# A change to a kernel

A Trainium2 kernel in Tile. Each change is traced through the code before it is run; then its result is given, and at the end why.

## The inputs

From the reference program:

~~~python
D_MODEL = 1024
BATCH = 1
SEQ = 512
DEPTH = 1
GRID_W = 64
CTX_LEN = 256
HEAD_DIM = 64
A_HEADS = 8
A_KV_HEADS = 2
A_GROUP = A_HEADS // A_KV_HEADS
A_WIDTH = A_HEADS * HEAD_DIM
B_HEADS = 4
B_V_DIM = 2 * HEAD_DIM
B_WIDTH = B_HEADS * B_V_DIM
N_BRANCH = 2
A_Q_COLS = A_HEADS * HEAD_DIM
A_KV_COLS = A_KV_HEADS * HEAD_DIM
B_QK_COLS = B_HEADS * 2 * HEAD_DIM
IN_SPLIT = [A_Q_COLS, A_KV_COLS, A_KV_COLS, B_QK_COLS, B_QK_COLS, B_WIDTH, D_MODEL, D_MODEL]
IN_COLS = sum(IN_SPLIT)
IN_OFFSETS = [int(v) for v in np.cumsum(IN_SPLIT)[:-1]]
ROPE_THETA = 10000.0
AXIS_PAIRS = HEAD_DIM // 4
Q_BLOCK = 128
N_EXPERTS = 32
TOP_K = 4
D_EXPERT = D_MODEL
SWIGLU_LIMIT = 7.0
SWIGLU_ALPHA = 1.702
MOE_BLOCK = 128
N_MOD = 6
EPS = 1e-6
SUBLN_EPS = 1e-5
kernel_name = "hybrid_gqa_diffattn_moe_dit_block"
~~~

The reference program's inputs, by name, type and shape:

~~~text
x: float32 [1, 512, 1024]
c: float32 [1, 1024]
ctx: float32 [1, 256, 1024]
c_ctx: float32 [1024]
w_ada: float32 [1, 1024, 6144]
b_ada: float32 [1, 6144]
norm_attn: float32 [1, 1024]
w_in: float32 [1, 1024, 4352]
q_norm_a: float32 [1, 64]
k_norm_a: float32 [1, 64]
q_norm_b: float32 [1, 64]
k_norm_b: float32 [1, 64]
lambda_q1: float32 [1, 64]
lambda_k1: float32 [1, 64]
lambda_q2: float32 [1, 64]
lambda_k2: float32 [1, 64]
subln_b: float32 [1, 128]
w_oa: float32 [1, 512, 1024]
w_ob: float32 [1, 512, 1024]
w_out: float32 [1, 1024, 1024]
norm_mlp: float32 [1, 1024]
router_w: float32 [1, 1024, 32]
router_b: float32 [1, 32]
w_gate: float32 [1, 32, 1024, 1024]
b_gate: float32 [1, 32, 1024]
w_up: float32 [1, 32, 1024, 1024]
b_up: float32 [1, 32, 1024]
w_down: float32 [1, 32, 1024, 1024]
b_down: float32 [1, 32, 1024]
~~~

## The kernel

This version passes the check below. Parts that the changes do not touch are left out, as marked.

~~~python
import math
from contextlib import ExitStack
import concourse.bass as bass
import concourse.tile as tile
from concourse import mybir
from concourse._compat import with_exitstack
FT = mybir.dt.float32
FR = mybir.dt.float32r
BF = mybir.dt.bfloat16
I32 = mybir.dt.int32
AF = mybir.ActivationFunctionType
OP = mybir.AluOpType
AX = mybir.AxisListType.X
PSUM = bass.MemoryType.PSUM
DRAM = bass.MemoryType.DRAM
T, TC, D, E = 512, 256, 1024, 32
NK = D // 128
HD = 64
EPS, SUBLN_EPS = 1e-6, 1e-5
LAM_INIT = 0.2
LIMIT, ALPHA = 7.0, 1.702
G_MAX = LIMIT / (1.0 + math.exp(-ALPHA * LIMIT))
QA, KA, VA, QB, KB, VB, GA, GB = 0, 512, 640, 768, 1280, 1792, 2304, 3328
# ... lines 24 to 29 left out
):
    nc = tc.nc
    PE, ACT, DVE, POOL, SP = nc.tensor, nc.scalar, nc.vector, nc.gpsimd, nc.sync
# ... lines 33 to 35 left out
    dram = ctx.enter_context(tc.tile_pool(name="dram", bufs=1, space=DRAM))
    h2d = dram.tile([T, D], FT, name="h2d")
    const = ctx.enter_context(tc.tile_pool(name="const", bufs=1))
    def open_pool(name, side=None, space=None, stack=None):
        s = stack if stack is not None else ctx
        kw = {}
        if side:
            kw["side"] = side
        if space:
            kw["space"] = space
        return s.enter_context(tc.tile_pool(name=name, bufs=1, **kw))
    def mm(o, l, r, start, stop):
        PE.matmul(o, l, r, start=start, stop=stop)
    def rep(ap, n):
        return ap[:, None, :].to_broadcast([ap.shape[0], n, ap.shape[1]])
    def col(ap, n):
        return ap[:, :, None].to_broadcast([ap.shape[0], ap.shape[1], n])
    marks = const.tile([128, 2, 128], FT, name="marks")
    SP.dma_start(marks, marks_in.rearrange("p (a q) -> p a q", a=2))
    ident = marks[:, 0]
    identr = const.tile([128, 128], FR, name="identr")
    DVE.tensor_copy(identr, ident)
    before = const.tile([128, 128], BF, name="before")
    DVE.tensor_copy(before, marks[:, 1])
    ones_b = const.tile([128, 128], BF, name="ones_b")
    DVE.memset(ones_b, 1.0)
    ones_f = const.tile([128, 128], FT, name="ones_f")
    DVE.memset(ones_f, 1.0)
    iota_e = const.tile([128, E], FT, name="iota_e")
    POOL.iota(iota_e, pattern=[[1, E]], base=0, channel_multiplier=0, allow_small_or_imprecise_dtypes=True)
    slots1 = const.tile([128, 128], FT, name="slots1")
    POOL.iota(slots1, pattern=[[1, 128]], base=1, channel_multiplier=0, allow_small_or_imprecise_dtypes=True)
    aux = const.tile([128, 4, 2, E], FT, name="aux")
    POOL.iota(aux[:, :, 0], pattern=[[128, 4], [0, E]], base=-T, channel_multiplier=1,
              allow_small_or_imprecise_dtypes=True)
    rkm = const.tile([128, 4, E], FT, name="rkm")
    Wov = const.tile([128, 4, E], FT, name="Wov")
    ones_e = const.tile([128, E], FT, name="ones_e")
    DVE.memset(ones_e, 1.0)
    cmax = const.tile([128, 1], I32, name="cmax")
    sil = const.tile([128, NK, 2], FT, name="sil")
# ... lines 77 to 79 left out
    wp = open_pool("wp", "left", stack=wst)
    acc = [gv.tile([128, D], FT, name=f"acc{j}") for j in range(2)]
    right = ExitStack()
    base = open_pool("base", "right", stack=right)
    gA = [base.tile([128, 4, T], FT, name=f"g{j}") for j in range(2)]
    yA = base.tile([128, 4, T], FT, name="y")
    rsq = base.tile([128, 4, 16], FT, name="rsq")
    gsub = base.tile([128, 1], FT, name="gsub")
    nlam = base.tile([128, 1], FT, name="nlam")
    cp = open_pool("cp", "right", stack=right)
    cTH = cp.tile([128, NK, TC], FR, name="cH")
    cTL = cp.tile([128, NK, TC], FR, name="cL")
    hst = ExitStack()
    hp = open_pool("hp", "right", stack=hst)
    hTH = hp.tile([128, NK, T], FR, name="hTH")
    hraw = [hp.tile([128, T], FT, name=f"l{k}") for k in range(NK)]
    rst = ExitStack()
    rop = open_pool("rop", "right", stack=rst)
    rope = rop.tile([128, 4, 2, 4, HD], FT, name="rope")
    gains = rop.tile([128, 4, HD], FT, name="gains")
    def load_raw(ap, a, b):
        raw = wp.tile([128, a, b], FT, name="wraw", bufs=3)
        SP.dma_start(raw, ap)
        return raw
    def split_w(raw, sub=None):
        a, b = raw.shape[1], raw.shape[2]
        h = wp.tile([128, a, b], FR, name="wh", bufs=4)
        l = wp.tile([128, a, b], FR, name="wl", bufs=4)
        ACT.copy(h, raw)
        (sub or DVE).tensor_sub(l, raw, h)
        return h, l
    def load_w(ap, a, b, sub=None):
        return split_w(load_raw(ap, a, b), sub)
    def rsqrt(pool, v, y, n, bufs=2):
        t = pool.tile([128, n], FT, name=f"rs_t{n}", bufs=bufs)
        DVE.tensor_scalar(y.bitcast(I32), v.bitcast(I32), 1, None, op0=OP.logical_shift_right)
        DVE.tensor_scalar(y.bitcast(I32), y.bitcast(I32), -1.0, float(0x5F3759DF), op0=OP.mult, op1=OP.add)
        for _ in range(3):
            DVE.scalar_tensor_tensor(t, y, -0.5, y, op0=OP.mult, op1=OP.mult)
            DVE.tensor_mul(t, t, v)
            DVE.scalar_tensor_tensor(y, t, 1.5, y, op0=OP.add, op1=OP.mult)
    start, pst = ExitStack(), ExitStack()
    sp = open_pool("sp", "left", stack=start)
    ps = open_pool("ps0", space=PSUM, stack=pst)
    cr = sp.tile([41, 128], FT, name="cr")
    SP.dma_start(cr, rows_in)
    chans = sp.tile([128, 8, HD], FT, name="h32", bufs=2)
    ACT.dma_start(chans, chans_in.to_broadcast([128, 8 * HD]).rearrange("p (j d) -> p j d", d=HD))
    rt = sp.tile([128, 2, 4, HD], FT, name="h32", bufs=2)
    ACT.dma_start(rt, rope_in.rearrange("p (a i d) -> p a i d", a=2, i=4))
    DVE.tensor_copy(gains, chans[:, 0:4])
    xin = sp.tile([128, 4, D], FT, name="xin")
    cin = sp.tile([128, 2, D], FT, name="cin")
    p_cols = ps.tile([128, 64], FT, name="pc", bufs=1)
    PE.transpose(p_cols[:, :41], cr, ident[:41, :41])
    cols = sp.tile([128, 41], FT, name="cols")
# ... lines 136 to 139 left out
    ACT.activation(s2, cc, AF.Tanh, scale=0.5)
    DVE.tensor_scalar(s2, s2, 0.5, 0.5, op0=OP.mult, op1=OP.add)
    DVE.tensor_mul(s2, s2, cc)
    sil4 = sp.tile([128, NK, 4], FT, name="sil4")
    DVE.memset(sil4, 0.0)
    silr = sp.tile([128, NK, 4], FR, name="silr")
# ... lines 146 to 149 left out
    ms = sp.tile([128, 8], FT, name="ms")
    rr = sp.tile([128, 8], FT, name="rr")
    def normalized(src, nt, o):
        v, r = ms[:, o:o + nt], rr[:, o:o + nt]
        junk = sp.tile([128, D], FT, name="junk", bufs=1)
        for i in range(nt):
            ACT.activation(junk, src[:, i], AF.Square, scale=1.0 / 32.0, accum_out=v[:, i:i + 1])
        DVE.tensor_scalar(v, v, EPS, None, op0=OP.add)
        rsqrt(sp, v, r, nt)
        for i in range(nt):
            DVE.tensor_scalar(src[:, i], src[:, i], r[:, i:i + 1], None, op0=OP.mult)
    le = sp.tile([128, 2], FT, name="le")
    lp = sp.tile([128, 2, HD], FT, name="lp")
    for a in range(2):
        DVE.tensor_mul(lp[:, a], chans[:, 4 + 2 * a], chans[:, 5 + 2 * a])
    DVE.reduce_sum(le, lp, axis=AX)
    ACT.activation(le, le, AF.Exp)
    DVE.tensor_sub(nlam, le[:, 1:2], le[:, 0:1])
    DVE.tensor_scalar(nlam, nlam, LAM_INIT, None, op0=OP.subtract)
# ... lines 169 to 175 left out
    def channels(ps, src, nt, k, dst, bufs):
        p = ps.tile([128, 4, 128], FT, name="ptr", bufs=bufs)
        for i in range(nt):
            PE.transpose(p[:, i], src[:, i, k * 128:(k + 1) * 128], ident)
        ACT.copy(dst, p[:, :nt].rearrange("p i t -> p (i t)"))
    p_mod = ps.tile([128, 4, 512], FT, name="pmod")
    p_mc = ps.tile([128, 16, 4], FT, name="pc", bufs=1)
    md = sp.tile([128, 16, 2], FT, name="md")
    def columns(hf):
        modr = sp.tile([4, 2, 512], FT, name="junk", bufs=1)
        for n in (2 * hf, 2 * hf + 1):
            (ACT.copy if n % 2 else DVE.tensor_copy)(modr[:, n % 2], p_mod[0:4, n])
            for j in range(4 * n, 4 * n + 4):
                PE.transpose(p_mc[:, j], modr[:, n % 2, (j % 4) * 128:(j % 4 + 1) * 128], ident[:4, :4])
        js = slice(8 * hf, 8 * hf + 8)
        pairs = p_mc[:, js].rearrange("p j (w a) -> p j w a", a=2)
        DVE.tensor_add(md[:, js], pairs[:, :, :, 0], col(cols[:, 24 + 8 * hf:32 + 8 * hf], 2))
        DVE.tensor_add(md[:, js], md[:, js], pairs[:, :, :, 1])
    for hf in range(2):
        for k in range(NK):
            w = w_ada[k * 128:(k + 1) * 128, hf * D:(hf + 1) * D].rearrange("p (o d) -> p o d", o=1)
            if k % 2:
                raw = sp.tile([128, 1, D], FT, name="araw", bufs=4)
# ... lines 199 to 217 left out
    def group_aps(c0, width):
        return [w_in[kc * 256:(kc + 1) * 256, c0:c0 + width].rearrange("(a p) c -> p a c", p=128) for kc in range(4)]
    def load_group(c0, width):
        return [load_w(ap, 2, width) for ap in group_aps(c0, width)]
# ... lines 222 to 225 left out
    Ac = sp.tile([128, NK, 2], FT, name="Ac")
    DVE.scalar_tensor_tensor(Ac, md[:, 8:16], 1.0, col(cols[:, 16:24], 2), op0=OP.add, op1=OP.mult)
    pst.close()
    def modulated(raw, k, w, H, L):
        n = raw.shape[1]
        h = sp.tile([128, 512], FT, name="h32", bufs=2)
        ACT.activation(H, raw, AF.Identity, bias=Bc[:, k, w:w + 1], scale=Ac[:, k, w:w + 1])
        POOL.tensor_scalar(h[:, :n], raw, Ac[:, k, w:w + 1], Bc[:, k, w:w + 1], op0=OP.mult, op1=OP.add)
        DVE.tensor_sub(L(), h[:, :n], H)
    hTL = []
    def low(k):
        hTL.append(hp.tile([128, T], FR, name=f"l{k}"))
        return hTL[k]
    def rows(i, k):
        if i < 4:
            return hTH[:, k, i * 128:(i + 1) * 128], hTL[k][:, i * 128:(i + 1) * 128]
        return cTH[:, k, (i - 4) * 128:(i - 3) * 128], cTL[:, k, (i - 4) * 128:(i - 3) * 128]
    def product3(p, h, l, wh, wl, first, last):
        mm(p, h, wh, first, False)
        mm(p, h, wl, False, False)
        mm(p, l, wh, False, last)
    def product3g(p, wh, wl, h, l, first, last):
        mm(p, wh, h, first, False)
        mm(p, wl, h, False, False)
        mm(p, wh, l, False, last)
    late = []
    def flush(n=0):
        while len(late) > n:
            late.pop(0)()
    def row_product(p, ws, width, i, ks):
        for k in ks:
            wh, wl = ws[k // 2][0][:, k % 2], ws[k // 2][1][:, k % 2]
            h, l = rows(i, k)
            product3(p[:, :width], h, l, wh, wl, k == 0, k == NK - 1)
    def project(ps, ws, width, tiles, done, lag=1, then=None):
        out = None
        for i in tiles:
            p = ps.tile([128, 512], FT, name="pp", bufs=6)
            row_product(p, ws, width, i, range(NK))
            if i == tiles[-1] and then:
                out = then()
            late.append(done(i, p))
            flush(lag)
        return out
    def qk_post(pp, p, nh, j, i, is_q, bufs=2):
        n = nh * HD
        src = p[:, :n]
        sq = pp.tile([128, 512], FT, name="sq", bufs=bufs)
        ACT.activation(sq[:, :n], src, AF.Square, scale=0.125)
        v = pp.tile([128, nh], FT, name=f"v{nh}", bufs=2)
        DVE.reduce_sum(v, sq[:, :n].rearrange("p (h d) -> p h d", d=HD), axis=AX)
        DVE.tensor_scalar(v, v, EPS, None, op0=OP.add)
        r = pp.tile([128, nh], FT, name=f"y{nh}", bufs=2)
        rsqrt(pp, v, r, nh)
        s3 = src.rearrange("p (h d) -> p h d", d=HD)
        o = pp.tile([128, 512], FT, name="qr", bufs=2)
# ... lines 282 to 292 left out
        S = rope[:, j, 1, i].rearrange("p (d two) -> p d two", two=2)
# ... lines 294 to 298 left out
    def split2(dst, src):
        ACT.copy(dst[:, :, 0], src)
        POOL.tensor_sub(dst[:, :, 1], src, dst[:, :, 0])
    def heads_transposed(ps, src, dst, i):
        for hh in range(2):
            pt = ps.tile([128, 4, 128], FR, name="ptr", bufs=2)
            for h in range(4):
                PE.transpose(pt[:, h], src[:, 4 * hh + h].rearrange("p a d -> p (a d)"), identr)
            ACT.copy(dst[:, 4 * hh:4 * hh + 4, i * 128:(i + 1) * 128], pt)
    pj = ExitStack()
    ps = open_pool("psA", space=PSUM, stack=pj)
    p_kva = [ps.tile([128, 512], FT, name="pp", bufs=6) for _ in range(6)]
    w_kva = []
    for kc in range(4):
# ... lines 313 to 317 left out
        if kc == 1:
            normalized(cin, 2, 4)
            craw = sp.tile([128, NK, TC], FT, name="xin")
# ... lines 321 to 329 left out
    QTA = [base.tile([128, 4, T], FR, name=f"g{2 + j}") for j in range(2)]
    KHA = ap_.tile([128, 2, T + TC], FR, name="KHA")
    KLA = ap_.tile([128, 2, T + TC], FR, name="KLA")
    VAs = ap_.tile([128, 6, 2, 128], FR, name="VAs")
    pp = open_pool("pp", "right", stack=pj)
    def qa_done(i, p):
        o = qk_post(pp, p, 8, 0, i, True)
        q2 = pp.tile([128, 8, 2, HD], FR, name="q2", bufs=2)
        split2(q2, o)
        def pe():
            for hh in range(2):
                pt = ps.tile([128, 4, 128], FR, name="ptr", bufs=2)
                for h in range(4):
                    PE.transpose(pt[:, h], q2[:, 4 * hh + h].rearrange("p a d -> p (a d)"), identr)
                ACT.copy(QTA[hh][:, :, i * 128:(i + 1) * 128], pt)
        return pe
    def kva_done(i, p):
# ... lines 347 to 351 left out
        k2 = pp.tile([128, 2, 2, 2, HD], FR, name="k2", bufs=4)
        ACT.copy(k2[:, 0], o4)
        POOL.tensor_sub(k2[:, 1], o4, k2[:, 0])
        def pe():
            pt = ps.tile([128, 2, 2, 128], FR, name="ptr", bufs=2)
            for hl in range(2):
                for h in range(2):
                    PE.transpose(pt[:, hl, h], k2[:, hl, h].rearrange("p a d -> p (a d)"), identr)
            ACT.copy(KHA[:, :, i * 128:(i + 1) * 128], pt[:, 0])
            ACT.copy(KLA[:, :, i * 128:(i + 1) * 128], pt[:, 1])
        return pe
    w_qa = load_group(QA, 512)
    for i in range(3):
        late.append(kva_done(i, p_kva[i]))
    for i in range(4):
        p = ps.tile([128, 512], FT, name="pp", bufs=6)
        row_product(p, w_qa, 512, i, range(NK))
        flush(max(3 - i, 1))
        if i < 3:
            late.append(kva_done(3 + i, p_kva[3 + i]))
        late.append(qa_done(i, p))
    at = ExitStack()
    def gate_raws(c0, m):
        return load_raw(w_in[:, c0 + m * 128:c0 + (m + 1) * 128].rearrange("(k p) c -> p k c", p=128), NK, 128)
    def gates(alloc, c0, dst, sub):
        nxt = split_w(gate_raws(c0, 0), sub)
        for m in range(NK):
            wh, wl = nxt
            p = alloc(m)
            for k in range(NK):
# ... lines 382 to 384 left out
                if k == NK - 1:
                    ACT.activation(dst[m // 4][:, m % 4], p, AF.Tanh, scale=0.5)
                if k % 2:
                    yield
    fill = gates(lambda m: ps.tile([128, T], FT, name="pp", bufs=6) if m == 0 else ps.tile([128, T], FT, name="pg", bufs=1),
                 GA, gA, POOL)
    for _ in range(3):
        next(fill)
    flush()
    next(fill)
    pj.close()
    tp = open_pool("tp", "right", stack=at)
    ps = open_pool("psB", space=PSUM, stack=at)
    def scores(ps, tp, q_of, kh, kl, rs, P, sm):
        S = ps.tile([128, 768], FT, name="S", bufs=2, padded_shape=[128, 1024])
        for n0, n1 in ((0, 512), (512, 768)):
            mm(S[:, n0:n1], q_of[0], kh[:, n0:n1], True, False)
            mm(S[:, n0:n1], q_of[1], kl[:, n0:n1], False, True)
        mx = tp.tile([128, 1], FT, name="mx", bufs=4)
        DVE.reduce_max(mx, S, axis=AX)
        nb = tp.tile([128, 1], FT, name="nb", bufs=4)
        DVE.tensor_scalar(nb, mx, rs, -1.0, op0=OP.mult, op1=OP.mult)
        ACT.activation(P, S, AF.Exp, bias=nb, scale=rs, accum_out=sm)
    def p_transposed(ps, Ps, kp):
        pt = ps.tile([128, 2, 256], FT, name="pt", bufs=2)
        for a in range(2):
            for qi in range(2):
                kt = 2 * kp + a
                PE.transpose(pt[:, a, qi * 128:(qi + 1) * 128], Ps[qi][:, kt * 128:(kt + 1) * 128], ident)
        return pt
    class UnitA:
        def __init__(self, qp, h):
            self.qp, self.h, self.kv, self.P, self.t = qp, h, h // 4, [], []
        def scores(self, qi):
            i, h = self.qp * 2 + qi, self.h
            P = tp.tile([128, 768], FT, name="P", bufs=6)
            sm = tp.tile([128, 1], FT, name="sm", bufs=4)
            qT = QTA[h // 4][:, h % 4, i * 128:(i + 1) * 128]
            scores(ps, tp, (qT, qT), KHA[:, self.kv], KLA[:, self.kv], rsq[:, i, h:h + 1], P, sm)
            r = tp.tile([128, 1], FT, name="r", bufs=4)
            DVE.reciprocal(r, sm)
            ACT.activation(P, P, AF.Copy, scale=r)
            self.P.append(P)
        def transpose(self, kp):
            pt = p_transposed(ps, self.P, kp)
            H = tp.tile([128, 2, 256], FR, name="ptH", bufs=3)
            L = tp.tile([128, 2, 256], FR, name="ptL", bufs=3)
            ACT.copy(H, pt)
            DVE.tensor_sub(L, pt, H)
            self.t.append((H, L))
        def values(self, kp):
            if kp == 0:
                self.yp = ps.tile([128, 256], FT, name="yp", bufs=1, padded_shape=[128, 512])
            H, L = self.t[kp]
            for a in range(2):
                kt = 2 * kp + a
                mm(self.yp, VAs[:, kt, self.kv], H[:, a], kt == 0, False)
                mm(self.yp, VAs[:, kt, self.kv], L[:, a], False, kt == 5)
        def end(self):
            tmp = tp.tile([64, 256], FT, name="ytmp", bufs=2)
            ACT.copy(tmp, self.yp[64:128])
            o = (self.h % 2) * 64
            DVE.tensor_add(yA[o:o + 64, self.h // 2, self.qp * 256:(self.qp + 1) * 256], self.yp[0:64], tmp)
# ... lines 448 to 469 left out
    a_stack.close()
    b_stack = ExitStack()
    bp = open_pool("bp", "left", stack=b_stack)
    KTB = bp.tile([128, 8, T + TC], FR, name="KTB")
    VBt = bp.tile([128, 6, 512], FT, name="VBt")
    pj = ExitStack()
    pp = open_pool("ppB", "right", stack=pj)
    ps = open_pool("psD", space=PSUM, stack=pj)
    def kb_done(i, p):
        o = qk_post(pp, p, 8, 3, i, False, 1)
        k2 = pp.tile([128, 8, 2, HD], FR, name="q2", bufs=2)
        split2(k2, o)
        return lambda: heads_transposed(ps, k2, KTB, i)
    def vb_done(i, p):
        ACT.copy(VBt[:, i], p)
        return lambda: None
    def qb_done(i, p):
        o = qk_post(pp, p, 8, 2, i, True, 1)
        POOL.tensor_copy(QBt[:, i], o.rearrange("p h d -> p (h d)"))
        return lambda: None
    w = project(ps, load_group(KB, 512), 512, range(6), kb_done, then=lambda: load_group(VB, 512))
    w = project(ps, w, 512, range(6), vb_done, then=lambda: load_group(QB, 512))
    QBt = cp.tile([128, 4, 512], FT, name="cH")
    project(ps, w, 512, range(4), qb_done)
    flush()
    gB = [base.tile([128, 4, T], FT, name=f"g{2 + j}") for j in range(2)]
    fill = gates(lambda m: ps.tile([128, T], FT, name="pp", bufs=6), GB, gB, DVE)
# ... lines 497 to 500 left out
    def ada_begin(a, j):
        POOL.memset(a, 0.0)
        SP.dma_start(a[0:1], b_ada[:, (2 + j) * D:(3 + j) * D])
    def ada_rest(a, j, k):
        raw = load_raw(w_ada[k * 128:(k + 1) * 128, (2 + j) * D:(3 + j) * D].rearrange("p (o d) -> p o d", o=1), 1, D)
        DVE.scalar_tensor_tensor(a, raw[:, 0], sil[:, k, 0:1], a, op0=OP.mult, op1=OP.add)
    def ada_end(ps, a, scale):
        for n in range(2):
            ns = slice(n * 512, (n + 1) * 512)
            p = ps.tile([128, 512], FT, name="po", bufs=2)
            mm(p, ones_f, a[:, ns], True, True)
            ACT.activation(a[:, ns], p, AF.Copy, scale=scale)
    ada_begin(acc[0], 0)
    ada_begin(acc[1], 1)
    g2 = ExitStack()
    ps = open_pool("psG", space=PSUM, stack=g2)
    for m in range(NK):
        ada_rest(acc[0], 0, m)
# ... lines 519 to 523 left out
    def out_raw(w, m2):
        return load_raw(w[:, m2 * 256:(m2 + 1) * 256].rearrange("(k p) c -> p k c", p=128), 4, 256)
    def out_products(alloc, w, yH, yL, done, sub):
        nxt = split_w(out_raw(w, 0), sub)
        for mi in range(NK):
# ... lines 529 to 532 left out
            for k in range(4):
# ... lines 534 to 538 left out
                yield
    ac = open_pool("ac", "right", stack=right)
    acc.append(ac.tile([128, D], FT, name="ac"))
    ada_begin(acc[2], 2)
    at = ExitStack()
    tp = open_pool("tpB", "right", stack=at)
    ps = open_pool("psE", space=PSUM, stack=at)
    yAH = tp.tile([128, 4, T], FR, name="yAH")
    yAL = tp.tile([128, 4, T], FR, name="yAL")
    s1 = tp.tile([128, 16], FT, name="s1")
    yv = ps.tile([128, 512], FT, name="yv", bufs=1)
    yp, pv = yv[:, 0:256], yv[:, 256:272]
    def queries(u):
        h, i0 = u.h, 2 * u.qp
        q4 = QBt[:, i0:i0 + 2, h * 128:(h + 1) * 128].rearrange("p i (m d) -> p m i d", m=2)
        qds = [tp.tile([128, 2, 2, 2, HD], FR, name=f"qd{hl}", bufs=1) for hl in range(2)]
        for m in range(2):
            q_dup = q4[:, m, :, None, :].to_broadcast([128, 2, 2, HD])
            ACT.copy(qds[0][:, m], q_dup)
            POOL.tensor_sub(qds[1][:, m], q_dup, qds[0][:, m])
        def pe():
            u.q = []
            for hl in range(2):
                QT = tp.tile([128, 2, 256], FR, name=f"qt{hl}", bufs=2)
                pq = ps.tile([128, 4, 128], FR, name="pt", bufs=2)
                for j in range(4):
                    PE.transpose(pq[:, j], qds[hl][:, j // 2, j % 2].rearrange("p a d -> p (a d)"), identr)
                ACT.copy(QT.rearrange("p m t -> p (m t)"), pq.rearrange("p i t -> p (i t)"))
                u.q.append(QT)
        return pe
    class UnitB:
        def __init__(self, h, qp):
            self.h, self.qp, self.P, self.t, self.pm = h, qp, [], [], []
        def scores(self, qi, m):
            i, h = self.qp * 2 + qi, self.h
            P = tp.tile([128, 768], FT, name="P", bufs=5)
            if m == 0:
                self.pm, self.sm = [], tp.tile([128, 1], FT, name="sm", bufs=4)
# ... lines 577 to 580 left out
            scores(ps, tp, (self.q[0][:, m, sl], self.q[1][:, m, sl]), kt, kt, rsq[:, i, rcol:rcol + 1], P,
                   self.sm if m else sums)
            self.pm.append(P)
            if m:
                r = tp.tile([128, 1], FT, name="r2", bufs=4)
                DVE.reciprocal(r, self.sm)
                DVE.scalar_tensor_tensor(r, sums, nlam, r, op0=OP.mult, op1=OP.mult)
                DVE.scalar_tensor_tensor(self.pm[0], P, r, self.pm[0], op0=OP.mult, op1=OP.add)
                self.P.append(self.pm[0])
        def transpose(self, kp):
            pt = p_transposed(ps, self.P, kp)
            F = tp.tile([128, 2, 256], FT, name="ptF", bufs=3)
            ACT.copy(F, pt)
            self.t.append(F)
        def values(self, kp):
            for a in range(2):
                kt = 2 * kp + a
                mm(yp, VBt[:, kt, self.h * 128:(self.h + 1) * 128], self.t[kp][:, a], kt == 0, kt == 5)
        def end(self):
            h, qp = self.h, self.qp
            if qp == 0:
                yBt[h] = tp.tile([128, T], FT, name="yB", bufs=1)
            ACT.copy(yBt[h][:, qp * 256:(qp + 1) * 256], yp)
            sq = tp.tile([128, 256], FT, name="sqB", bufs=1)
            ACT.activation(sq, yp, AF.Square)
            def pe():
                for qi in range(2):
                    i = qp * 2 + qi
                    mm(pv[:, 4 * h + i:4 * h + i + 1], sq[:, qi * 128:(qi + 1) * 128], ones_f[:, 0:1], True, True)
                if qp:
                    subln(h)
            late.append(pe)
    yBt = {}
    def subln(h):
        hs = slice(4 * h, 4 * h + 4)
        v = tp.tile([128, 4], FT, name="v4", bufs=2)
        t = tp.tile([128, 4], FT, name="t4", bufs=2)
        DVE.scalar_tensor_tensor(v, s1[:, hs], SUBLN_EPS, s1[:, hs], op0=OP.mult, op1=OP.mult)
        DVE.scalar_tensor_tensor(v, pv[:, hs], 1.0 / 128.0, v, op0=OP.mult, op1=OP.add)
        rsqrt(tp, v, t, 4)
        def pe():
            p = ps.tile([128, T], FT, name="pt", bufs=2)
            for i in range(4):
                mm(p[:, i * 128:(i + 1) * 128], t[:, i:i + 1].to_broadcast([128, 128]), ident, True, True)
            y = yBt[h]
            DVE.scalar_tensor_tensor(y, y, gsub, p, op0=OP.mult, op1=OP.mult)
            ACT.copy(yBH[:, h], y)
            DVE.tensor_sub(yBL[:, h], y, yBH[:, h])
        late.append(pe)
    def merge_a(m, p):
        g = gA[m // 4][:, m % 4]
        DVE.scalar_tensor_tensor(g, g, 1.0, p, op0=OP.add, op1=OP.mult)
    units = [UnitB(h, qp) for h in range(4) for qp in range(2)]
    q_first = queries(units[0])
    for k in range(4):
        ACT.copy(yAH[:, k], yA[:, k])
        POOL.tensor_sub(yAL[:, k], yA[:, k], yAH[:, k])
    fill = out_products(lambda m: ps.tile([128, T], FT, name="pg", bufs=1), w_oa, yAH, yAL, merge_a, POOL)
    q_first()
    yBH = cp.tile([128, 4, T], FR, name="cL")
    yBL = base.tile([128, 4, T], FR, name="y")
# ... lines 642 to 677 left out
    def merge_b(m, p):
        a, b = gA[m // 4][:, m % 4], gB[m // 4][:, m % 4]
        DVE.scalar_tensor_tensor(b, b, 1.0, p, op0=OP.add, op1=OP.mult)
        DVE.tensor_add(b, b, a)
        if m % 4 == 3:
            j = m // 4
            h = base.tile([128, 4, T], FR, name=f"g{j}")
            l = base.tile([128, 4, T], FR, name="g2") if j else cp.tile([128, 4, T], FR, name="cH")
            for k in range(4):
                ACT.copy(h[:, k], gB[j][:, k])
                DVE.tensor_sub(l[:, k], gB[j][:, k], h[:, k])
            mTH.append(h)
            mTL.append(l)
    for _ in out_products(lambda m: ps.tile([128, 768], FT, name="S", bufs=2, padded_shape=[128, 1024])[:, :T],
                          w_ob, yBH, yBL, merge_b, DVE):
        pass
    at.close()
    b_stack.close()
    f1 = ExitStack()
    rp = open_pool("rp", "right", stack=right)
    fp = open_pool("fp", "right", stack=f1)
    ps = open_pool("psH", space=PSUM, stack=f1)
    x1 = fp.tile([128, 4, D], FT, name="x1")
    gm_bc = rp.tile([128, 2, D], FT, name="raw1")[:, 0]
    for i in range(4):
        POOL.dma_start(x1[:, i], x2[i * 128:(i + 1) * 128])
    ga_bc, sh_bc, sc_bc = acc
    nm = fp.tile([128, D], FT, name="nm")
    POOL.dma_start(nm, norm_mlp.to_broadcast([128, D]))
    rw = fp.tile([128, NK, E], FT, name="rw")
    POOL.dma_start(rw, router_w[0].rearrange("(k p) e -> p k e", p=128))
    rb = fp.tile([128, E], FT, name="rb")
    POOL.dma_start(rb, router_b.to_broadcast([128, E]))
    ada_begin(gm_bc, 3)
    bias = rp.tile([64, 3, D], FR, name="bias")
    sel = rp.tile([64, E], FR, name="sel")
    DVE.tensor_copy(sel[0:32], identr[0:32, 0:32])
    DVE.tensor_copy(sel[32:64], identr[32:64, 32:64])
    def expert_bias(j, b):
        braw = fp.tile([32, D], FT, name="braw")
        POOL.dma_start(braw, b[0])
        if j == 1:
            DVE.tensor_scalar(braw, braw, 1.0, None, op0=OP.add)
        ACT.copy(bias[0:32, j], braw)
        DVE.tensor_sub(bias[32:64, j], braw, bias[0:32, j])
    def routed(i):
        xi = x1[:, i]
        ms = fp.tile([128, 1], FT, name="ms2", bufs=2)
        r = fp.tile([128, 1], FT, name="r1", bufs=2)
        h2 = fp.tile([128, D], FT, name="h2", bufs=2)
        ACT.activation(h2, xi, AF.Square, scale=1.0 / 32.0, accum_out=ms)
        DVE.tensor_scalar(ms, ms, EPS, None, op0=OP.add)
        rsqrt(fp, ms, r, 1)
        DVE.scalar_tensor_tensor(h2, xi, r, sc_bc, op0=OP.mult, op1=OP.mult)
        DVE.tensor_add(h2, h2, sh_bc)
        POOL.dma_start(h2d[i * 128:(i + 1) * 128], h2)
        POOL.dma_start(out2[i * 128:(i + 1) * 128], xi)
        lg = fp.tile([128, E], FT, name="lg", bufs=2)
        mk = fp.tile([128, E], FT, name="mk", bufs=2)
        m8 = fp.tile([128, 8], FT, name="m8", bufs=2)
        hT = fp.tile([128, NK, 128], FT, name="hT", bufs=2)
        def transposes():
            pt = ps.tile([128, NK, 128], FT, name="pt", bufs=1)
            for k in range(NK):
                PE.transpose(pt[:, k], h2[:, k * 128:(k + 1) * 128], ident)
            ACT.copy(hT, pt)
        def logits():
            pl = ps.tile([128, E], FT, name="pl", bufs=2)
            for k in range(NK):
                mm(pl, hT[:, k], rw[:, k], k == 0, k == NK - 1)
            DVE.tensor_add(lg, pl, rb)
            DVE.max(m8, lg)
            gt = fp.tile([128, E], FT, name="gt", bufs=2)
            eq = fp.tile([128, E], FT, name="eq", bufs=2)
            need = fp.tile([128, 1], FT, name="need", bufs=2)
            DVE.tensor_scalar(gt, lg, m8[:, 3:4], None, op0=OP.is_gt)
            DVE.tensor_scalar(eq, lg, m8[:, 3:4], None, op0=OP.is_equal)
            DVE.reduce_sum(need, gt, axis=AX)
            DVE.tensor_scalar(need, need, -1.0, 4.0, op0=OP.mult, op1=OP.add)
            sc = fp.tile([128, E], FT, name="scn", bufs=2)
            DVE.tensor_tensor_scan(sc, ones_e, eq, 0.0, op0=OP.mult, op1=OP.add)
            DVE.scalar_tensor_tensor(eq, sc, need, eq, op0=OP.is_le, op1=OP.mult)
            mkb = const.tile([128, E], BF, name="mkb", bufs=4)
            DVE.tensor_add(mkb, gt, eq)
            masks.append(mkb)
            DVE.tensor_add(mk, gt, eq)
        def ranks():
            pr = ps.tile([128, E], FT, name="pl", bufs=2)
            mm(pr, before, masks[i], True, i == 0)
            for j in range(i):
                mm(pr, ones_b, masks[j], False, j == i - 1)
            nv = fp.tile([128, 1], FT, name="nv", bufs=2)
            DVE.tensor_scalar(nv, m8[:, 0:1], -1.0, None, op0=OP.mult)
            ex = fp.tile([128, E], FT, name="ex", bufs=2)
            ACT.activation(ex, lg, AF.Exp, bias=nv)
            DVE.tensor_mul(ex, ex, mk)
            sm = fp.tile([128, 1], FT, name="sme", bufs=2)
            DVE.reduce_sum(sm, ex, axis=AX)
            DVE.reciprocal(sm, sm)
            W = aux[:, i, 1]
            DVE.tensor_scalar(W, ex, sm, None, op0=OP.mult)
            DVE.scalar_tensor_tensor(rkm[:, i], pr, 1.0, mk, op0=OP.add, op1=OP.mult)
            DVE.scalar_tensor_tensor(Wov[:, i], rkm[:, i], 128.5, W, op0=OP.is_gt, op1=OP.mult)
        return transposes, logits, ranks
    def out_group(n):
        return [load_w(w_out[kc * 256:(kc + 1) * 256, n * 512:(n + 1) * 512].rearrange("(a p) c -> p a c", p=128), 2, 512)
                for kc in range(4)]
    masks, stages = [], []
    ws = out_group(0)
    for n in range(2):
        ns = slice(n * 512, (n + 1) * 512)
        for i in range(4):
            p = ps.tile([128, 512], FT, name="po", bufs=2)
            for k in range(NK):
                wh, wl = ws[k // 2][0][:, k % 2], ws[k // 2][1][:, k % 2]
                h, l = (t[k // 4][:, k % 4, i * 128:(i + 1) * 128] for t in (mTH, mTL))
                product3(p, h, l, wh, wl, k == 0, k == NK - 1)
            if n == 0 and i == 0:
                ada_end(ps, acc[0], 0.5)
                ada_end(ps, acc[1], 1.0)
                ada_end(ps, acc[2], 1.0)
                DVE.scalar_tensor_tensor(sc_bc, sc_bc, 1.0, nm, op0=OP.add, op1=OP.mult)
            if n == 0 and i == 3:
                ws = out_group(1)
            t = fp.tile([128, 512], FT, name="xt", bufs=2)
            DVE.tensor_mul(t, p, ga_bc[:, ns])
            DVE.tensor_add(x1[:, i, ns], x1[:, i, ns], t)
            if n:
                stages.append(routed(i))
                for back, s in ((1, 0), (2, 1), (2, 2)):
                    if i >= back:
# ... lines 809 to 812 left out
                if i:
                    expert_bias(i - 1, (b_gate, b_up, b_down)[i - 1])
    wst.close()
    ex = ExitStack()
    xp = open_pool("xp", "left", stack=ex)
    order = []
    for e in range(E):
# ... lines 820 to 828 left out
    def ahead(n):
        while len(ready) < n and at_block[0] < len(order):
            w, e, cs = order[at_block[0]]
            pool, tag = places[at_block[0] % len(places)]
            raw = pool.tile([128, 2, D], FT, name=tag)
            SP.dma_start(raw, w[e, cs * 256:(cs + 1) * 256].rearrange("(a p) f -> p a f", p=128))
            wh = xp.tile([128, 2, D], FR, name="wh", bufs=4)
            ACT.copy(wh, raw)
            wl = xp.tile([128, 2, D], FR, name="wl", bufs=3)
            DVE.tensor_sub(wl, raw, wh)
            ready.append((wh, wl))
            at_block[0] += 1
    stages[3][0]()
    stages[2][1]()
    stages[2][2]()
    stages[3][1]()
    stages[3][2]()
    ada_end(ps, gm_bc, 1.0)
    ahead(2)
    gm_last = gv.tile([128, D], FT, name="acc0")
    ACT.copy(gm_last, gm_bc)
    gm_bc = gm_last
    f1.close()
    ep = open_pool("ep", "right", stack=ex)
    ps = open_pool("psM", space=PSUM, stack=ex)
    def product(p, H, L):
        for cs in range(4):
            ahead(1)
            wh, wl = ready.pop(0)
            for a in range(2):
                k = 2 * cs + a
                for lhs, rhs in ((H, wh), (L, wh), (H, wl)):
                    for n in range(2):
                        ns = slice(n * 512, (n + 1) * 512)
                        mm(p[:, ns], lhs[:, k], rhs[:, a, ns], False, k == NK - 1 and rhs is wl)
            ahead(2)
    def transposed(src):
        pt = ps.tile([128, NK, 128], FT, name="pt", bufs=1)
        for k in range(NK):
            PE.transpose(pt[:, k], src[:, k * 128:(k + 1) * 128], ident)
        H = ep.tile([128, NK, 128], FR, name="tH", bufs=3)
        L = ep.tile([128, NK, 128], FR, name="tL", bufs=3)
        ACT.copy(H, pt)
        DVE.tensor_sub(L, pt, H)
        return H, L
    def placed(e):
        pi = ps.tile([128, NK, 128], FT, name="pt", bufs=1)[:, 0, 0:2]
        for i in range(4):
            oh = ep.tile([128, 128], FT, name="oh", bufs=2)
            POOL.tensor_scalar(oh, slots1, rkm[:, i, e:e + 1], None, op0=OP.is_equal)
            mm(pi, oh, aux[:, i, :, e], i == 0, i == 3)
        ix = ep.tile([128, 1], I32, name="ix", bufs=4)
        w = ep.tile([128, 1], FT, name="wsl", bufs=4)
        DVE.tensor_scalar(ix, pi[:, 0:1], float(T), None, op0=OP.add)
        DVE.tensor_copy(w, pi[:, 1:2])
        return ix, w
    def gathered(e):
        place[e] = placed(e)
        POOL.indirect_dma_start(
            out=xg[e % 2], out_offset=None, in_=h2d,
            in_offset=bass.IndirectOffsetOnAxis(ap=place[e][0][:, 0:1], axis=0), bounds_check=T - 1, oob_is_err=False)
    def biased(p, e, j):
        for n in range(2):
            ns = slice(n * 512, (n + 1) * 512)
            mm(p[:, ns], sel[:, e:e + 1].to_broadcast([64, 128]), bias[:, j, ns], True, False)
    def down(e, act):
        H, L = act
        py = ps.tile([128, D], FT, name="py", bufs=1)
        biased(py, e, 2)
        product(py, H, L)
        y = ep.tile([128, D], FT, name="ya", bufs=2)
        DVE.scalar_tensor_tensor(y, py, place[e][1], gm_bc, op0=OP.mult, op1=OP.mult)
        POOL.indirect_dma_start(
            out=out2, out_offset=bass.IndirectOffsetOnAxis(ap=place[e][0][:, 0:1], axis=0),
            in_=y, in_offset=None, bounds_check=T - 1, oob_is_err=False, compute_op=OP.add)
    place, xg = {}, []
    for b in range(2):
        t = ep.tile([128, D], FT, name=f"xg{b}")
        POOL.memset(t, 0.0)
        xg.append(t)
    gathered(0)
    XT = transposed(xg[0])
    prev = None
    for e in range(E):
        H, L = XT
        pg = ps.tile([128, D], FT, name="pg", bufs=1)
        biased(pg, e, 0)
        product(pg, H, L)
        if e + 1 < E:
            gathered(e + 1)
        g = ep.tile([128, D], FT, name="g", bufs=1)
        ACT.activation(g, pg, AF.Gelu_apprx_sigmoid)
        if prev is not None:
            down(e - 1, prev)
        if e + 1 < E:
            XT = transposed(xg[(e + 1) % 2])
        pu = ps.tile([128, D], FT, name="pu", bufs=1)
        biased(pu, e, 1)
        product(pu, H, L)
        u = ep.tile([128, D], FT, name="u", bufs=1)
        DVE.tensor_scalar(u, pu, LIMIT + 1.0, 1.0 - LIMIT, op0=OP.min, op1=OP.max)
        DVE.scalar_tensor_tensor(u, g, G_MAX, u, op0=OP.min, op1=OP.mult)
        prev = transposed(u)
        if e == 0:
            pr = ps.tile([128, NK, 128], FT, name="pt", bufs=1)[:, 0, 0:E]
            for j in range(4):
                mm(pr, ones_b, masks[j], j == 0, j == 3)
            cm = ep.tile([128, 1], FT, name="cm")
            DVE.reduce_max(cm, pr, axis=AX)
            DVE.tensor_copy(cmax, cm)
    down(E - 1, prev)
    ex.close()
    right.close()
    count = nc.values_load(cmax[0:1, 0:1], min_val=0, max_val=T)
    with tc.If(count > 128):
        vs = ExitStack()
        vp = open_pool("vp", stack=vs)
        ps = open_pool("psI", space=PSUM, stack=vs)
        xT = vp.tile([128, NK, T], FT, name="xT")
        acc = vp.tile([128, 4, D], FT, name="accv")
        POOL.memset(acc, 0.0)
        now = vp.tile([128, 1], FT, name="now")
        DVE.memset(now, 0.0)
        for i in range(4):
            t = vp.tile([128, D], FT, name="vt", bufs=2)
            SP.dma_start(t, h2d[i * 128:(i + 1) * 128])
            p = ps.tile([128, NK, 128], FT, name="vpt")
            for k in range(NK):
                PE.transpose(p[:, k], t[:, k * 128:(k + 1) * 128], ident)
            ACT.copy(xT[:, :, i * 128:(i + 1) * 128], p)
        with tc.For_i(0, E, 1) as e:
            gw = vp.tile([128, NK, D], FT, name="gw")
            uw = vp.tile([128, NK, D], FT, name="uw")
            dw = vp.tile([128, NK, D], FT, name="dw")
            for wt, w in ((gw, w_gate), (uw, w_up), (dw, w_down)):
                SP.dma_start(wt, w[bass.ds(e, 1)].rearrange("o (k p) f -> p (o k) f", p=128))
            gb = vp.tile([128, 3, D], FT, name="gb")
            for j, b in enumerate((b_gate, b_up, b_down)):
                SP.dma_start(gb[:, j], b[0][bass.ds(e, 1)].to_broadcast([128, D]))
            m = vp.tile([128, E], FT, name="vm")
            DVE.tensor_scalar(m, iota_e, now, None, op0=OP.is_equal)
            DVE.tensor_scalar(now, now, 1.0, None, op0=OP.add)
            for i in range(4):
                wc = vp.tile([128, 1], FT, name="wc", bufs=2)
                wm = vp.tile([128, E], FT, name="wm", bufs=2)
                DVE.tensor_mul(wm, m, Wov[:, i])
                DVE.reduce_sum(wc, wm, axis=AX)
                gu = []
                for j, wt in enumerate((gw, uw)):
                    p = ps.tile([128, D], FT, name=f"vp{j}")
                    for n in range(2):
                        ns = slice(n * 512, (n + 1) * 512)
                        for k in range(NK):
                            mm(p[:, ns], xT[:, k, i * 128:(i + 1) * 128], wt[:, k, ns], k == 0, k == NK - 1)
                    t = vp.tile([128, D], FT, name=f"vg{j}")
                    DVE.tensor_add(t, p, gb[:, j])
                    gu.append(t)
                g, u = gu
                DVE.tensor_scalar(g, g, LIMIT, None, op0=OP.min)
                s = vp.tile([128, D], FT, name="vs")
                ACT.activation(s, g, AF.Sigmoid, scale=ALPHA)
                DVE.tensor_mul(g, g, s)
                DVE.tensor_scalar(u, u, LIMIT, -LIMIT, op0=OP.min, op1=OP.max)
                DVE.scalar_tensor_tensor(u, u, 1.0, g, op0=OP.add, op1=OP.mult)
                p = ps.tile([128, NK, 128], FT, name="vpt")
                for k in range(NK):
                    PE.transpose(p[:, k], u[:, k * 128:(k + 1) * 128], ident)
                aT = vp.tile([128, NK, 128], FT, name="aT")
                ACT.copy(aT, p)
                p = ps.tile([128, D], FT, name="vp0")
                for n in range(2):
                    ns = slice(n * 512, (n + 1) * 512)
                    for k in range(NK):
                        mm(p[:, ns], aT[:, k], dw[:, k, ns], k == 0, k == NK - 1)
                DVE.tensor_add(u, p, gb[:, 2])
                DVE.scalar_tensor_tensor(acc[:, i], u, wc, acc[:, i], op0=OP.mult, op1=OP.add)
        for i in range(4):
            DVE.tensor_mul(acc[:, i], acc[:, i], gm_bc)
            POOL.dma_start(out2[i * 128:(i + 1) * 128], acc[:, i], accum_op=OP.add)
        vs.close()
    gst.close()
_INS = ["x", "c", "ctx", "c_ctx", "w_ada", "b_ada", "norm_attn", "w_in", "q_norm_a", "k_norm_a", "q_norm_b",
        "k_norm_b", "lambda_q1", "lambda_k1", "lambda_q2", "lambda_k2", "subln_b", "w_oa", "w_ob", "w_out",
        "norm_mlp", "router_w", "router_b", "w_gate", "b_gate", "w_up", "b_up", "w_down", "b_down"]
_OUTS = [((1, 512, 1024), "float32")]
def _rope_tables():
    import numpy as np
    rows, gw, pairs = 512 // 64, 64, 16
    row = np.repeat(np.arange(rows, dtype=np.float32), gw)
    colm = np.tile(np.arange(gw, dtype=np.float32), rows)
    inv = (np.float32(1.0) / np.float32(10000.0) ** (np.arange(pairs, dtype=np.float32) / np.float32(pairs))).astype(np.float32)
    ang = np.concatenate([row[:, None] * inv, colm[:, None] * inv], axis=-1).astype(np.float32)
    c, s = np.cos(ang), np.sin(ang)
    t = np.stack([np.repeat(c, 2, axis=1), np.stack([-s, s], axis=-1).reshape(rows * gw, 64)])
    return np.ascontiguousarray(t.reshape(2, 4, 128, 64).transpose(2, 0, 1, 3).reshape(128, 512), np.float32)
def kernel(**inputs):
    import numpy as _np
# ... lines 1026 to 1028 left out
    from concourse.bass_utils import run_bass_kernel_spmd as _run
    nc = _bacc.Bacc("TRN2", target_bir_lowering=False, num_devices=1)
    arrays, args = {}, []
    feed = [(n, _np.ascontiguousarray(inputs[n])) for n in _INS]
    flat = {n: _np.reshape(inputs[n], -1) for n in _INS if inputs[n].size <= 6144}
    feed += [
# ... lines 1035 to 1038 left out
        ("rope", _rope_tables()),
        ("marks", _np.concatenate([_np.eye(128), _np.triu(_np.ones((128, 128)), 1)], axis=1).astype(_np.float32)),
    ]
    for name, a in feed:
        arrays[f"in_{name}_dram"] = a
        args.append(nc.dram_tensor(f"in_{name}_dram", a.shape, _mybir.dt.from_np(a.dtype), kind="ExternalInput").ap())
    for i, (shape, dtype) in enumerate(_OUTS):
        dt = _mybir.dt.from_np(_np.dtype(dtype))
        args.append(nc.dram_tensor(f"out_{i}_dram", shape, dt, kind="ExternalOutput").ap())
# ... lines 1048 to 1050 left out
    got = tuple(r.results[0][f"out_{i}_dram"] for i in range(len(_OUTS)))
    return got[0]
~~~

## The check

Each version is built for the chip and then run in the instruction-level simulator with its race detector on. The run must end, and the outputs must be finite and agree with the reference within bounds. A version can fail by a data race, a semaphore race, a deadlock, NaN or inf, wrong values, a read of memory that it has not written, or a refusal by the build. The simulator fills memory that was never written with NaN and refuses most reads of bytes that still belong to an earlier tile. Tile gives a tile its slot at its first write; tiles of one tag take their slots in the order in which the code first writes them, while other ready work may be reordered; a deadlock over slots is found when the kernel is built. The race detector takes semaphore waits and drains, with what follows from them, as order. Queue order serves between TensorE's matmuls and transposes, except in the row-tile case below; on another engine it does not order a compute instruction's write after an earlier compute instruction's read, whatever the distance. It also counts as data races, when nothing orders them, two engines on one PSUM bank and 32-partition quadrant, reads included; two matmuls from different row tiles of one tiling mode into one bank and quadrant; and two Pool instructions in which different Q7 cores both read or both write the same 16 partitions, the cores being counted from each operand's start partition. A wait on an engine's compute instruction covers its earlier compute instructions. Most reads of SBUF or PSUM bytes last written under another tensor's name are refused, padding included.

## Change 1, to the kernel above

~~~diff
--- before.py
+++ after.py
@@ -505,11 +505,11 @@
         raw = load_raw(w_ada[k * 128:(k + 1) * 128, (2 + j) * D:(3 + j) * D].rearrange("p (o d) -> p o d", o=1), 1, D)
         DVE.scalar_tensor_tensor(a, raw[:, 0], sil[:, k, 0:1], a, op0=OP.mult, op1=OP.add)
     def ada_end(ps, a, scale):
+        p = ps.tile([128, D], FT, name="py", bufs=1)
         for n in range(2):
             ns = slice(n * 512, (n + 1) * 512)
-            p = ps.tile([128, 512], FT, name="po", bufs=2)
-            mm(p, ones_f, a[:, ns], True, True)
-            ACT.activation(a[:, ns], p, AF.Copy, scale=scale)
+            mm(p[:, ns], ones_f, a[:, ns], True, True)
+            ACT.activation(a[:, ns], p[:, ns], AF.Copy, scale=scale)
     ada_begin(acc[0], 0)
     ada_begin(acc[1], 1)
     g2 = ExitStack()
@@ -693,10 +693,10 @@
         pass
     at.close()
     b_stack.close()
-    f1 = ExitStack()
+    ex, f1 = ExitStack(), ExitStack()
     rp = open_pool("rp", "right", stack=right)
     fp = open_pool("fp", "right", stack=f1)
-    ps = open_pool("psH", space=PSUM, stack=f1)
+    ps = open_pool("psM", space=PSUM, stack=ex)
     x1 = fp.tile([128, 4, D], FT, name="x1")
     gm_bc = rp.tile([128, 2, D], FT, name="raw1")[:, 0]
     for i in range(4):
@@ -714,7 +714,7 @@
     DVE.tensor_copy(sel[0:32], identr[0:32, 0:32])
     DVE.tensor_copy(sel[32:64], identr[32:64, 32:64])
     def expert_bias(j, b):
-        braw = fp.tile([32, D], FT, name="braw")
+        braw = fp.tile([32, D], FT, name="hT", bufs=1)
         POOL.dma_start(braw, b[0])
         if j == 1:
             DVE.tensor_scalar(braw, braw, 1.0, None, op0=OP.add)
@@ -725,8 +725,7 @@
         ms = fp.tile([128, 1], FT, name="ms2", bufs=2)
         r = fp.tile([128, 1], FT, name="r1", bufs=2)
         h2 = fp.tile([128, D], FT, name="h2", bufs=2)
-        ACT.activation(h2, xi, AF.Square, scale=1.0 / 32.0, accum_out=ms)
-        DVE.tensor_scalar(ms, ms, EPS, None, op0=OP.add)
+        DVE.scalar_tensor_tensor(ms, sqs[:, i, 0:1], EPS, sqs[:, i, 1:2], op0=OP.add, op1=OP.add)
         rsqrt(fp, ms, r, 1)
         DVE.scalar_tensor_tensor(h2, xi, r, sc_bc, op0=OP.mult, op1=OP.mult)
         DVE.tensor_add(h2, h2, sh_bc)
@@ -735,14 +734,15 @@
         lg = fp.tile([128, E], FT, name="lg", bufs=2)
         mk = fp.tile([128, E], FT, name="mk", bufs=2)
         m8 = fp.tile([128, 8], FT, name="m8", bufs=2)
-        hT = fp.tile([128, NK, 128], FT, name="hT", bufs=2)
+        hT = fp.tile([128, NK, 128], FT, name="hT", bufs=1)
         def transposes():
             pt = ps.tile([128, NK, 128], FT, name="pt", bufs=1)
             for k in range(NK):
                 PE.transpose(pt[:, k], h2[:, k * 128:(k + 1) * 128], ident)
             ACT.copy(hT, pt)
         def logits():
-            pl = ps.tile([128, E], FT, name="pl", bufs=2)
+            py = ps.tile([128, D], FT, name="py", bufs=1)
+            pl = py[:, 0:E]
             for k in range(NK):
                 mm(pl, hT[:, k], rw[:, k], k == 0, k == NK - 1)
             DVE.tensor_add(lg, pl, rb)
@@ -762,7 +762,7 @@
             masks.append(mkb)
             DVE.tensor_add(mk, gt, eq)
         def ranks():
-            pr = ps.tile([128, E], FT, name="pl", bufs=2)
+            pr = ps.tile([128, D], FT, name="py", bufs=1)[:, 512:512 + E]
             mm(pr, before, masks[i], True, i == 0)
             for j in range(i):
                 mm(pr, ones_b, masks[j], False, j == i - 1)
@@ -783,11 +783,12 @@
         return [load_w(w_out[kc * 256:(kc + 1) * 256, n * 512:(n + 1) * 512].rearrange("(a p) c -> p a c", p=128), 2, 512)
                 for kc in range(4)]
     masks, stages = [], []
+    sqs = fp.tile([128, 4, 2], FT, name="sqs")
     ws = out_group(0)
     for n in range(2):
         ns = slice(n * 512, (n + 1) * 512)
         for i in range(4):
-            p = ps.tile([128, 512], FT, name="po", bufs=2)
+            p = ps.tile([128, D], FT, name=("pg", "pu")[i % 2], bufs=1)[:, ns]
             for k in range(NK):
                 wh, wl = ws[k // 2][0][:, k % 2], ws[k // 2][1][:, k % 2]
                 h, l = (t[k // 4][:, k % 4, i * 128:(i + 1) * 128] for t in (mTH, mTL))
@@ -802,6 +803,7 @@
             t = fp.tile([128, 512], FT, name="xt", bufs=2)
             DVE.tensor_mul(t, p, ga_bc[:, ns])
             DVE.tensor_add(x1[:, i, ns], x1[:, i, ns], t)
+            ACT.activation(t, x1[:, i, ns], AF.Square, scale=1.0 / 32.0, accum_out=sqs[:, i, n:n + 1])
             if n:
                 stages.append(routed(i))
                 for back, s in ((1, 0), (2, 1), (2, 2)):
@@ -813,7 +815,6 @@
                 if i:
                     expert_bias(i - 1, (b_gate, b_up, b_down)[i - 1])
     wst.close()
-    ex = ExitStack()
     xp = open_pool("xp", "left", stack=ex)
     order = []
     for e in range(E):
@@ -838,11 +839,33 @@
             DVE.tensor_sub(wl, raw, wh)
             ready.append((wh, wl))
             at_block[0] += 1
+    place, xg = {}, []
+    for b in range(2):
+        t = xp.tile([128, D], FT, name=f"xg{b}")
+        POOL.memset(t, 0.0)
+        xg.append(t)
     stages[3][0]()
     stages[2][1]()
     stages[2][2]()
     stages[3][1]()
     stages[3][2]()
+    def placed(e):
+        pi = ps.tile([128, NK, 128], FT, name="pt", bufs=1)[:, 0, 0:2]
+        for i in range(4):
+            oh = xp.tile([128, 128], FT, name="oh", bufs=2)
+            POOL.tensor_scalar(oh, slots1, rkm[:, i, e:e + 1], None, op0=OP.is_equal)
+            mm(pi, oh, aux[:, i, :, e], i == 0, i == 3)
+        ix = xp.tile([128, 1], I32, name="ix", bufs=4)
+        w = xp.tile([128, 1], FT, name="wsl", bufs=4)
+        DVE.tensor_scalar(ix, pi[:, 0:1], float(T), None, op0=OP.add)
+        DVE.tensor_copy(w, pi[:, 1:2])
+        return ix, w
+    def gathered(e):
+        place[e] = placed(e)
+        POOL.indirect_dma_start(
+            out=xg[e % 2], out_offset=None, in_=h2d,
+            in_offset=bass.IndirectOffsetOnAxis(ap=place[e][0][:, 0:1], axis=0), bounds_check=T - 1, oob_is_err=False)
+    gathered(0)
     ada_end(ps, gm_bc, 1.0)
     ahead(2)
     gm_last = gv.tile([128, D], FT, name="acc0")
@@ -850,7 +873,6 @@
     gm_bc = gm_last
     f1.close()
     ep = open_pool("ep", "right", stack=ex)
-    ps = open_pool("psM", space=PSUM, stack=ex)
     def product(p, H, L):
         for cs in range(4):
             ahead(1)
@@ -871,22 +893,6 @@
         ACT.copy(H, pt)
         DVE.tensor_sub(L, pt, H)
         return H, L
-    def placed(e):
-        pi = ps.tile([128, NK, 128], FT, name="pt", bufs=1)[:, 0, 0:2]
-        for i in range(4):
-            oh = ep.tile([128, 128], FT, name="oh", bufs=2)
-            POOL.tensor_scalar(oh, slots1, rkm[:, i, e:e + 1], None, op0=OP.is_equal)
-            mm(pi, oh, aux[:, i, :, e], i == 0, i == 3)
-        ix = ep.tile([128, 1], I32, name="ix", bufs=4)
-        w = ep.tile([128, 1], FT, name="wsl", bufs=4)
-        DVE.tensor_scalar(ix, pi[:, 0:1], float(T), None, op0=OP.add)
-        DVE.tensor_copy(w, pi[:, 1:2])
-        return ix, w
-    def gathered(e):
-        place[e] = placed(e)
-        POOL.indirect_dma_start(
-            out=xg[e % 2], out_offset=None, in_=h2d,
-            in_offset=bass.IndirectOffsetOnAxis(ap=place[e][0][:, 0:1], axis=0), bounds_check=T - 1, oob_is_err=False)
     def biased(p, e, j):
         for n in range(2):
             ns = slice(n * 512, (n + 1) * 512)
@@ -901,12 +907,6 @@
         POOL.indirect_dma_start(
             out=out2, out_offset=bass.IndirectOffsetOnAxis(ap=place[e][0][:, 0:1], axis=0),
             in_=y, in_offset=None, bounds_check=T - 1, oob_is_err=False, compute_op=OP.add)
-    place, xg = {}, []
-    for b in range(2):
-        t = ep.tile([128, D], FT, name=f"xg{b}")
-        POOL.memset(t, 0.0)
-        xg.append(t)
-    gathered(0)
     XT = transposed(xg[0])
     prev = None
     for e in range(E):
~~~

### Trace

1. Hunks, in order.
 - `ada_end`: one `py` tile [128, 1024] (two banks) replaces two `po` tiles.
 - `ex` is made earlier, and `psM` is opened in place of `psH`.
 - `braw` takes tag `hT`, bufs=1.
 - `routed`: mean square from `sqs[:, i, 0:1]` and `sqs[:, i, 1:2]`; `hT` goes from 2 slots to 1.
 - `logits` and `ranks`: slices of `py` replace `pl`.
 - Output projection: `pg`/`pu` halves replace `po`; `sqs` is allocated, with an added Square per half.
 - `xg`, `placed`, `gathered` and `gathered(0)` move from `ep` to `xp`, ahead of the last `ada_end`.
 - The later `psM` opening and the old definitions are removed.

2. PSUM size. Tags in `psM` are `py`, `pt`, `pg` and `pu`, each 4 KiB per partition with bufs=1: 4 x 2 banks = 8 banks, exactly all of PSUM. `psE` was closed by `at.close()`. The close of `psG` lies in left-out lines; the passing code opened `psE` and `psH` after it. `psH` itself is gone.

3. `ada_end`. n=0 writes `p[:, 0:512]` (first bank) and ACT reads it; n=1 writes the second bank. PE in bank two beside ACT in bank one touches different banks. Each matmul has start and stop True and is 512 columns wide. The in-place ACT write of `a[:, ns]` follows the matmul through `p`. Legal and ordered.

4. Projection. At n=0, i=0 `p` is `pg[:, 0:512]`, i=1 `pu[:, 0:512]`, i=2 `pg` again after `DVE.tensor_mul(t, p, ga_bc[:, ns])` has read it. At n=1 `[:, 512:1024]` is written and read, the last being `pu` for i=3. Each read covers only the half just written, so no stale half is touched. `ga_bc` gets its `ada_end` between the i=0 products and that multiply, through `py`, so the live `pg` is not in the way.

5. Squares. `ACT.activation(t, x1[:, i, ns], AF.Square, scale=1.0 / 32.0, accum_out=sqs[:, i, n:n + 1])` gives the sum of x²/1024 over 512 columns. Both halves plus EPS equal the old mean square plus EPS. For i=0, column 0 is written at n=0 and column 1 at n=1, before `routed(0)`; for i=3 likewise. ACT overwrites `t` after DVE has read it in the `x1` addition; that is a cross-engine dependency on one tile, and Tile generates its semaphore. `h2` no longer receives the junk square; its first write is the DVE product. `sqs` exists before any call to `routed`.

6. `logits` and `ranks`. `pl` is columns 0:32 of bank one of a `py` tile, `pr` columns 512:544 of bank two of the next. Both chains begin with start True, and the readers take exactly those columns. The `py` order is three `ada_end` tiles, then pl0, pr0, pl1, pr1 and so on to pr3, then gm's. Each has its readers within the same call.

7. The single `hT` slot. The loop over `((1, 0), (2, 1), (2, 2))` calls stages in a body that is left out; the tuples and `if i >= back` indicate `stages[i - back][s]`. That reading agrees with the explicit calls after the loop, `stages[3][0]`, `stages[2][1]`, `stages[2][2]`. First writes under the tag are then braw0, braw1, braw2 (n=0, i=1 to 3), hT0, hT1, hT2, hT3. hT1 needs hT0 released, but `logits(0)` reads hT0 only at i=2, after the code has written hT1. Is this a slot deadlock?

8. The waits are followed as a graph. hT1 waits for the logits0 matmuls. Those need hT0 (written), `rw` (loaded) and `py`, whose previous holder is `ada_end(acc[2])`. hT1 is not among these. So logits0 is ready work that can be placed ahead of the blocked `ACT.copy(hT, pt)`. Then hT0 is released, and hT1 may be written.

9. Middle trip: hT2 needs hT1 released by logits1. That needs `py` back from pr0, read by DVE in ranks0, which needs masks[0] from logits0. Meanwhile pt1 is held until hT1 is written, and pt2 follows; nothing in the chain to hT1 needs pt2. Last trip: hT3 needs hT2 released by logits2, which needs pr1. `h2` has two slots: h2(2) waits on transposes(0) and its store, h2(3) on transposes(1), which needs only pt0. So the graph has no cycle. The price is overlap, not termination.

10. Widths of the shared slot. `braw` is [32, 1024] fp32 and `hT` [128, 8, 128] fp32: both 4096 bytes per partition. Every read of `braw` covers the 32 partitions that its DMA wrote, and every `hT` read follows a full copy.

11. Space. `xp` grows by xg 8192, oh 1024, ix and wsl about 256 (each padded to 32 bytes): 9472 bytes. In the expert phase this merely moves out of `ep`, so that total is unchanged. In the earlier phase `fp` now coexists with the larger `xp`. Its printed tiles are x1 16384, nm 4096, rw 1024, rb 128, h2 8192, hT 4096, xt 4096, six [128, 32] pairs 1536 and about 480 of small ones: 40032 bytes. The reduced `ep` holds tH 12288, tL 12288, ya 8192, g 4096, u 4096 and cm 32: 40992. Everything beneath is common, so the early phase needs no more than the later one that already fitted. This spares the hidden `places` and `gv` sizes.

12. Moved gather. `placed(0)` reads `rkm[:, i, 0:1]` and `aux[:, i, :, 0]` for i=0..3; `stages[3][2]()` has just written the last of them, and the iota wrote the position half at the start. Its `pi` takes the `pt` slot after pt3 was copied out. The indirect DMA reads `h2d`, whose four stores were issued in `routed`; the tracked DRAM tile carries their completion. `xg[0]` was zeroed by the Pool memset, so skipped rows are finite.

13. Pool neighbours. The memsets and the `oh` comparisons start at partition 0 over 128 partitions, so each Q7 core keeps to its own sixteen. No Pool operand is in PSUM, as the Trainium skill's PSUM page demands.

14. Closures and closing. `ex` inside `ranks` is local. `gathered` reads `xp`, live until `ex.close()`. `f1.close()` now removes `fp` while `xp` on the other side is open, with `psM` in another memory. `ep` opens on the right after it, and `ex` later unwinds ep, xp, psM. `down` still finds `place[e]` in the moved dictionary.

15. Weighing. The riskiest new access is the one-slot `hT` shared by `hT` and `braw`, written in code before the reader that frees it. It closes because `mm(pl, hT[:, k], rw[:, k], k == 0, k == NK - 1)` depends on none of the blocked writes. Remaining doubt lies in the left-out stage lines and in how readily the scheduler advances logits0. The forecast is that the version passes.

Verdict before the run: it passes the check (chance of passing: 80 in 100).

### Result

The version passed the check.

## Why change 1 passed

A near version deadlocked:

~~~text
DeadlockException: Deadlock detected!
Tile raw0_5968 (needed by I-5969, InstDMACopy from kernel.py::835) is waiting for a slot of tag 'raw0' (without tag= or offset=, a tile's tag is its name) of pool 'rp' (bufs=1); all of that tag's slots are held by raw0_5758.
Tile g0_5858 (needed by I-5859, InstDMACopy from kernel.py::835) is waiting for a slot of tag 'g0' (without tag= or offset=, a tile's tag is its name) of pool 'base' (bufs=1); all of that tag's slots are held by g0_4981.
[cut]
~~~

From that version to this one:

~~~diff
--- before.py
+++ after.py
@@ -506,9 +506,9 @@
         DVE.scalar_tensor_tensor(a, raw[:, 0], sil[:, k, 0:1], a, op0=OP.mult, op1=OP.add)
     def ada_end(ps, a, scale):
+        p = ps.tile([128, D], FT, name="py", bufs=1)
         for n in range(2):
             ns = slice(n * 512, (n + 1) * 512)
-            p = ps.tile([128, D], FT, name=("pg", "pu")[n], bufs=1)[:, ns]
-            mm(p, ones_f, a[:, ns], True, True)
-            ACT.activation(a[:, ns], p, AF.Copy, scale=scale)
+            mm(p[:, ns], ones_f, a[:, ns], True, True)
+            ACT.activation(a[:, ns], p[:, ns], AF.Copy, scale=scale)
     ada_begin(acc[0], 0)
     ada_begin(acc[1], 1)
~~~

The tightest place is the first trip of the output projection. At `n == 0` and `i == 0`, `p` is a `pg` tile with `bufs=1`. It stays live until `DVE.tensor_mul(t, p, ga_bc[:, ns])`, and `ga_bc` is `acc[0]`, which `ada_end(ps, acc[0], 0.5)`, called between those lines, must first finish. In code order, `ada_end` is therefore called while `pg` is held. `p = ps.tile([128, D], FT, name="py", bufs=1)` takes a different tag, whose tile is freed by ACT's own copies, so all three calls run and the multiply follows.

The near version took `("pg", "pu")[n]` in `ada_end`. Its first trip then needs `pg`, held by `p`, whose last reader needs what that trip writes: a cycle on every schedule.

The printed message names only downstream prefetches. Tile g0_5858 waits on g0_4981, likely the `h` tile of `merge_b`, which the stuck projection still has to read; raw0_5968 waits behind raw0_5758, likely an earlier prefetch whose own readers have not run. The `pg` pair is likely in the cut part.

In the kernel before the change, `po` with `bufs=2` left a second slot for `ada_end`. The deciding rule comes from the code: a one-slot tag must not be requested again by work that its holder's last reader needs.

On a chip. No chip run of this version is shown, and a pass in the simulator leaves that open.

The trace in hindsight. Step 4 decided it: `ada_end` runs "through `py`, so the live `pg` is not in the way", which is the exact line by which the near version differs. The final step ranked the shared `hT` slot as riskier; its argument, that logits0 does not depend on hT1, holds, and the pass settles that the build found an order. The sums 9472, 40032 and 40992 recount correctly. Step 7 rested on left-out stage lines, inferred from the tuples and the explicit calls after the loop; step 2 left the close of `psG` to unseen lines.

To carry over. When PSUM tags are merged down to one slot each, check every helper called while a tile of a tag is live: if that tile's last reader needs the helper's result, the helper must not request that one-slot tag there; another tag or a second slot is one way out.
